# A change to a kernel

A Trainium2 kernel in raw Bass. Each change is traced through the code before it is run; then its result is given, and at the end why.

## The inputs

From the reference program:

~~~python
D_MODEL = 1024
BATCH = 1
SEQ = 512
DEPTH = 1
HEAD_DIM = 64
ATT_SLOTS = 8
DIL_PATTERNS = ((128, 1), (512, 4), (2048, 16))
N_DIL = 3
ATT_SUBHEADS = ATT_SLOTS * N_DIL
ATT_BLOCK = 128
ATT_Q = ATT_SUBHEADS * HEAD_DIM
ATT_KV = ATT_SLOTS * HEAD_DIM
ALIBI_MAX_EXP = 8.0
CONV_CH = 512
CONV_K = 31
MLSTM_HEADS = 4
MLSTM_DH = 128
MLSTM_W = MLSTM_HEADS * MLSTM_DH
MLSTM_CONV_K = 4
MLSTM_CHUNK = 128
N_BRANCH = 3
N_GROUPS_MOE = 4
EXPERTS_PER_GROUP = 8
N_EXPERTS = N_GROUPS_MOE * EXPERTS_PER_GROUP
TOP_K = 2
D_EXPERT = 256
MOE_BLOCK = 128
PLE_DIM = 256
EPS = 1e-6
SPLITS = (ATT_Q, ATT_KV, ATT_KV, 2 * CONV_CH, MLSTM_W, MLSTM_W, MLSTM_W, MLSTM_W,
          MLSTM_HEADS, MLSTM_HEADS, N_BRANCH * D_MODEL)
D_IN = sum(SPLITS)
SPLIT_IDX = tuple(int(c) for c in np.cumsum(SPLITS)[:-1])
kernel_name = "hybrid_dilated_conv_mlstm_hmoe"
~~~

The reference program's inputs, by name, type and shape:

~~~text
x: float32 [1, 512, 1024]
p: float32 [1, 1, 512, 256]
g_mix: float32 [1, 1024]
w_in: float32 [1, 1024, 8712]
conv_w: float32 [1, 31, 512]
conv_b: float32 [1, 512]
conv_ln_g: float32 [1, 512]
conv_ln_b: float32 [1, 512]
mlstm_conv_w: float32 [1, 4, 1024]
mlstm_conv_b: float32 [1, 1024]
mlstm_i_bias: float32 [1, 4]
mlstm_f_bias: float32 [1, 4]
w_br_att: float32 [1, 512, 1024]
w_br_conv: float32 [1, 512, 1024]
w_br_mlstm: float32 [1, 512, 1024]
w_out: float32 [1, 1024, 1024]
g_ffn: float32 [1, 1024]
w_router_g: float32 [1, 1024, 4]
b_router_g: float32 [1, 4]
w_router_e: float32 [1, 1024, 32]
b_router_e: float32 [1, 32]
w_exp_gate: float32 [1, 32, 1024, 256]
w_exp_up: float32 [1, 32, 1024, 256]
w_exp_down: float32 [1, 32, 256, 1024]
g_ple: float32 [1, 1024]
w_ple_gate: float32 [1, 1024, 1024]
w_ple_proj: float32 [1, 256, 1024]
g_final: float32 [1024]
~~~

## The kernel

This version passes the check below. Parts that the changes do not touch are left out, as marked.

~~~python
from contextlib import ExitStack
import numpy as np
import concourse.bass as bass
from concourse import mybir
F32 = mybir.dt.float32
F32R = mybir.dt.float32r
I32 = mybir.dt.int32
ALU = mybir.AluOpType
ACT = mybir.ActivationFunctionType
AXX = mybir.AxisListType.X
P = 128
D = 1024
SEQ = 512
T = SEQ // P
KD = D // P
# ... lines 16 to 23 left out
DH = 128
# ... lines 25 to 30 left out
M_AT = (0, 4 * P, 7 * P, 9 * P)
# ... lines 32 to 39 left out
RING = 7
# ... lines 41 to 43 left out
_C = {}
# ... lines 45 to 50 left out
    _at += _n
NCONST = _at
G_MIX, G_FFN, G_PLE, CONV_W, CONV_B, LN_G, LN_B, MCONV, EPS_COL, IF_BIAS, NCHAN = (
    0, 8, 16, 24, 148, 152, 156, 160, 200, 201, 202)
def constants():
    c = np.zeros((P, NCONST), np.float32)
    def put(name, value):
        at, n = _C[name]
        c[:, at:at + n] = value
    row, col = np.arange(P)[:, None], np.arange(P)[None, :]
    put("ident", row == col)
    put("upper", row < col)
    put("ones", 1.0)
    put("mean", 1.0 / CH)
    put("causal", np.where(row > col, BIG, 0.0))
    for name, dil, blocks in (("dist1", 1, 2), ("dist4", 4, 4), ("dist16", 16, 4)):
        d = row + (blocks - 1) * P - np.arange(blocks * P)[None, :]
        ok = (d >= 0) & (d % dil == 0) & (d <= dil * STEPS)
        put(name, np.where(ok, -d, -BIG))
    sel = np.zeros((P, 4, P))
    for h in range(4):
        sel[h, h] = 1.0
    put("sel", sel.reshape(P, 4 * P))
    put("rev32", NEXP - np.arange(NEXP)[None])
    put("iota48", np.arange(NBLK)[None])
    put("rev4", NGROUP - np.arange(NGROUP)[None])
    put("limit", BLK * np.arange(1, 8)[None])
    j = np.arange(1, 3 * SLOTS + 1, dtype=np.float32)
    slopes = (np.float32(2.0) ** (-np.float32(8.0) * j / np.float32(24))).reshape(3, SLOTS // 2, 2)
    put("slope", slopes.transpose(1, 2, 0).reshape(1, -1))
    k, t = np.divmod(np.arange(2 * T), T)
    ids = np.stack([t[None] * P + row, k[None] * SEQ + t[None] * P + row], 2)
    put("ids", (2 * ids - 2 * OUT_OF_RANGE).reshape(P, 4 * T))
    put("slot64", np.arange(P)[None] % BLK)
    put("nowhere", 2 * OUT_OF_RANGE + (row >= BLK))
    return c
def build(nc, x, consts, chan, g_mix, r_bias, g_final, w_cm, w_tm, w_if, w_gate, w_branch, w_out,
          w_router, w_expert, w_pg, w_pp, pT, out):
    normed = nc.dram_tensor("normed", [SEQ, D], F32, kind="Internal").ap()
    expert_rows = nc.dram_tensor("expert_rows", [2 * SEQ, D], F32, kind="Internal").ap()
    x2_rows = nc.dram_tensor("x2_rows", [SEQ, D], F32, kind="Internal").ap()
    bound_rows = nc.dram_tensor("bound_rows", [4 * SEQ], F32, kind="Internal").ap()
    with ExitStack() as ctx:
        offset_of = {}
        def sb(name, shape, dt=F32):
            offset_of[name] = -(-nc.sbuf_base // 32) * 32
            return ctx.enter_context(nc.sbuf_tensor(name, shape, dt))
        def sem(name):
            return ctx.enter_context(nc.semaphore(name))
        x_sb = sb("x_sb", [P, T, D])
        hT = sb("hT", [P, KD, SEQ])
        mT = sb("mT", [P, KD, SEQ])
# ... lines 103 to 109 stand in the diff
        hT_parts = parts_in("hT_parts", "hT", [P, KD, SEQ])
        mT_parts = parts_in("mT_parts", "mT", [P, KD, SEQ])
        low_parts = parts_in("low_parts", "arena", [P, 36 * 256], 48 * 256)
        y_low = parts_in("y_low", "yT", [P, 3, ROUNDS, SEQ])
        y_parts = parts_in("y_parts", "arena", [P, 32 * 256], 16 * 256)
        r_b = sb("r_b", [P, 36])
        small = sb("small", [P, 96])
        banks = [ctx.enter_context(nc.psum_tensor(f"bank{i}", [P, 512], F32)) for i in range(8)]
        PA, PB, S_1, S_4, S_16, TR, OUT, MM = banks
        def const(name, rows=P):
            at, n = _C[name]
            return cst[0:rows, at:at + n]
        ident, ones = const("ident"), const("ones")
        class Place:
            def __init__(self, kib, memory=arena):
                self.at = int(kib * 256)
                self.memory = memory
            def take(self, *shape):
# ... lines 128 to 134 stand in the diff
                                            **dict(zip(names, shape)))
                return piece
        pl = Place(0)
        bias = pl.take(2, 1280)
        bias_flat = arena[:, 0:2560]
        sc = pl.take(2, 1280)
        psm = pl.take(2, SEQ)
        pT_sb = pl.take(2, SEQ)
        oatt = pl.take(T, P)
        ypad = pl.take(CONV_K - 1 + SEQ)
        cacc = pl.take(2, SEQ)
        sgt = pl.take(SEQ)
        qT = pl.take(3, SEQ)
        kT = pl.take(SEQ)
        gone = pl.at
        wcm = Place(48).take(4, KD * P)
        wtm = Place(64).take(KD, 3 * P)
        assert gone <= 48 * 256, gone
        pl = Place(76)
        tmv = pl.take(T, 3 * P + 1)
        raw = pl.take(2, MCONV_K - 1 + SEQ)
        qk = pl.take(2, SEQ)
        sqk = pl.take(2, SEQ)
        mb = pl.take(4, SEQ)
        mbd = sqk[:, 0, :]
        wm = pl.take(1280)
# ... lines 161 to 167 stand in the diff
        gmix_row = Place(33).take(D)
        if_sum, forget, forget_log = (Place(10 + 2 * i).take(SEQ) for i in range(3))
        w_if_low = Place(64).take(KD, 36)
        wg = [Place(48).take(3, KD * P), Place(66).take(3, KD * P)]
        wb = [Place(60).take(3, 4 * P), Place(78).take(3, 4 * P)]
        wo = Place(84).take(KD, D)
        lnt = Place(66).take(ROUNDS, SEQ)
        sgl = Place(92).take(ROUNDS, SEQ)
        pl = Place(112)
        rst = pl.take(SEQ)
        lnr = pl.take(SEQ)
        sgm = Place(24).take(3, SEQ)
        merged_T = Place(0).take(KD, SEQ)
        yflat = yT[:, :, :, :].rearrange("p b r s -> p (b r s)")
        n2 = yflat[:, 0:T * D].rearrange("p (t d) -> p t d", t=T)
        ple_rows = [Place(at, memory).take(D) for at, memory in ((16, yflat), (20, yflat), (16, arena), (20, arena))]
        x_flat = x_sb[:, :, :].rearrange("p t d -> p (t d)")
# ... lines 185 to 190 stand in the diff
        work = cst[:, 5 * P:5 * P + 1792]
        xT = [work[:, b * 512:(b + 1) * 512].rearrange("p (k h s) -> p k h s", k=KD // 2, h=2) for b in range(2)]
        h_high, h_low = mT_parts, hT_parts
        wtm_high = x_parts[:, 0:3 * D].rearrange("p (k c) -> p k c", k=KD)
        w_if_high = x_parts[:, 0:KD * 36].rearrange("p (k c) -> p k c", k=KD)
        w_if_low_parts = Place(16, low_parts).take(KD, 36)
        cm_high = [cm_high_b, x_parts[:, 3 * D:4 * D]]
        gate_high = [x_parts[:, br * D:(br + 1) * D] for br in range(3)]
        wcm_low = Place(0, low_parts).take(4, KD * P)
        wtm_low = Place(16, low_parts).take(KD, 3 * P)
        wg_low = [Place(at, low_parts).take(3, KD * P) for at in (0, 18)]
        wb_low = [Place(at, low_parts).take(3, 4 * P) for at in (12, 30)]
        y_high = [Place(at, y_parts).take(ROUNDS, SEQ) for at in (14, 0, 22)]
        wb_high = [x_parts[:, 3 * D:3 * D + 512], x_parts[:, 3 * D + 512:4 * D], Place(30, y_parts).take(4 * P)]
        hx = [work[:, 1024 + b * P:1024 + (b + 1) * P].rearrange("p (j s) -> p j s", j=2) for b in range(2)]
        sgx = [work[:, 1280 + b * P:1280 + (b + 1) * P] for b in range(2)]
# ... lines 207 to 213 stand in the diff
        yk = [yk01[:, 0], yk01[:, 1], yk23[:, 0], yk23[:, 1]]
        gfin_sb = pl.take(D)
        turn_banks = ((PA, PB), (S_1, S_4), (S_16, TR), (OUT, MM))
        mflat = mT[:, :, :].rearrange("p k s -> p (k s)")
        xr = [mflat[:, b * 512:(b + 1) * 512] for b in range(ROWS)]
        yr = [mflat[:, (ROWS + b) * 512:(ROWS + b + 1) * 512] for b in range(ROWS)]
        normed_halves = normed.rearrange("s (h c) -> (s h) c", h=2)
        expert_halves = expert_rows.rearrange("s (h c) -> (s h) c", h=2)
        GU, HT, Y, HIT, HIT_WEIGHT, OVER_HIT = (MM, S_1), S_4, (OUT, S_16), PA, S_16, PB
        wr_sb = sb("wr_sb", [P, KD, 36])
        rl = sb("rl", [P, T, 36])
        le = sb("le", [P, T, NEXP])
        oh = sb("oh", [P, 2, T, NEXP])
        tmp = sb("tmp", [P, 8, NEXP])
        oh4 = sb("oh4", [P, T, NGROUP])
        k_swapped = nc.alloc_sbuf_tensor_at("k_swapped", [P, SEQ], F32, offset=offset_of["le"])
        t4 = sb("t4", [P, T, NGROUP])
        cc = sb("cc", [P, T + 1, NEXP])
        ov = sb("ov", [P, 3, NEXP])
        per = sb("per", [P, 12, 2, T])
        ctl = sb("ctl", [1, 16], I32)
        ctlf = sb("ctlf", [1, 16])
        table = sb("table", [P, 2, NBLK], I32)
        table_weight = sb("table_weight", [P, NBLK])
        gidx = sb("gidx", [P, 1, 1], I32)
        sidx = sb("sidx", [P, 1, 1], I32)
        entries_ids = mflat[:, 0:512].rearrange("p (a w e) -> p a w e", a=2 * T, w=2)
        entries_weight = mflat[:, 2048:2304].rearrange("p (a e) -> p a e", a=2 * T)
        slot_of = mflat[:, 2304:2816].rearrange("p (a j) -> p a j", a=2 * T)
        over_cmp = mflat[:, 2816:3040].rearrange("p (e m) -> p e m", m=7)
        over_slot = mflat[:, 3072:3584].rearrange("p (a j) -> p a j", a=2 * T)
        over_entries = mflat[:, 3584:3968].rearrange("p (a w b) -> p a w b", a=2 * T, w=3)
        over_column = mflat[:, 3968:4096].rearrange("p (a b) -> p a b", a=2 * T)
        over_ids = mflat[0:1, 3072:3072 + MAX_OVER * NEXP].rearrange("p (b e) -> p b e", e=NEXP)
        def logits_in(t):
            return TR[:, 256 + t * 36:256 + (t + 1) * 36] if t < T - 1 else MM[:, 0:36]
        def table_w(col):
            return table_weight[:, col:col + 1] if isinstance(col, int) else table_weight[:, bass.ds(col, 1)]
        ss, rr, ss2, rr2, ss3, rr3, ss4, rr4 = (small[:, 4 * i:4 * i + 4] for i in range(8))
        mx3 = small[:, 32:38].rearrange("p (b g) -> p b g", b=2)
        nmx = small[:, 38:40]
        den = small[:, 40:48]
        rden = small[:, 48:56]
        ucol = sb("ucol", [P, T, 4])
        ecol = sb("ecol", [P, T, 4])
        first_square, first_mean = small[:, 56:57], small[:, 57:58]
        slope_now = sb("slope_now", [P, 6])
        md = sb("md", [P, 2, T])
        x_loaded = [sem(f"x_loaded{t}") for t in range(T)]
        chan_loaded = sem("chan_loaded")
        ident_loaded = sem("ident_loaded")
        consts_loaded = sem("consts_loaded")
        w_if_loaded = sem("w_if_loaded")
        params_loaded = sem("params_loaded")
# ... lines 268 to 306 left out
        slope_ready = sem("slope_ready")
        bias_ready = sem("bias_ready")
        mbd_ready = sem("mbd_ready")
        scores_done = sem("scores_done")
        biased = sem("biased")
        negmax_ready = sem("negmax_ready")
        exps_done = sem("exps_done")
        pool_step = sem("pool_step")
        probs_ready = sem("probs_ready")
        probs_turned = sem("probs_turned")
        pt_ready = sem("pt_ready")
        pv_done = sem("pv_done")
        rden_ready = sem("rden_ready")
        att_out = sem("att_out")
        att_turned = sem("att_turned")
        m_scores = sem("m_scores")
        m_weights = sem("m_weights")
        m_weighted = sem("m_weighted")
        m_num = sem("m_num")
        sgo_ready = sem("sgo_ready")
        md_step = sem("md_step")
        ym_ready = sem("ym_ready")
        ym_turned = sem("ym_turned")
        y_ready = sem("y_ready")
        ln_mm = sem("ln_mm")
        ln_step = sem("ln_step")
        ln_act = sem("ln_act")
        yconv_ready = sem("yconv_ready")
        mw_loaded = [sem("mw_loaded0"), sem("mw_loaded1")]
        bw_loaded = [sem("bw_loaded0"), sem("bw_loaded1")]
        gate_open = sem("gate_open")
        gate_done = sem("gate_done")
        branch_done = sem("branch_done")
        gate_read = sem("gate_read")
        branch_read = sem("branch_read")
        merge_step = sem("merge_step")
        merged = sem("merged")
        wo_loaded = sem("wo_loaded")
        x2_mm = sem("x2_mm")
        x2_ready = sem("x2_ready")
        x2_squared = sem("x2_squared")
        n2_ready = sem("n2_ready")
        n2_stored = sem("n2_stored")
        x2_turned = sem("x2_turned")
        h2_ready = sem("h2_ready")
        last_mean_ready = sem("last_mean_ready")
        last_root_ready = sem("last_root_ready")
        logits_done = sem("logits_done")
        routed = sem("routed")
        slots_ready = sem("slots_ready")
        table_ready = sem("table_ready")
        pw_loaded = sem("pw_loaded")
# ... lines 359 to 364 stand in the diff
        xT_ready = sem("xT_ready")
        up_done = sem("up_done")
        gate_sig = sem("gate_sig")
        gate_mul = sem("gate_mul")
        h_swished = sem("h_swished")
        h_turned = sem("h_turned")
        hx_ready = sem("hx_ready")
        down_done = sem("down_done")
        y_scaled = sem("y_scaled")
        rows_scattered = [sem(f"rows_scattered{b}") for b in range(ROWS)]
        ov_w = sem("ov_w")
        ov_gathered = sem("ov_gathered")
        ov_all = sem("ov_all")
        rows_loaded = [sem(f"rows_loaded{t}") for t in range(T)]
        pg_loaded = [sem("pg_first_loaded"), sem("pg_second_loaded")]
        x3_ready = sem("x3_ready")
        x3_squared = sem("x3_squared")
        x3_rstd = sem("x3_rstd")
        x3_turned = sem("x3_turned")
        h3_split = sem("h3_split")
        pg_mm = sem("pg_mm")
        pg_sig = sem("pg_sig")
        x4_ready = sem("x4_ready")
        x4_squared = sem("x4_squared")
        out_ready = sem("out_ready")
        stored = sem("stored")
        N_PARAMS = 2
        TM_AFTER = 6
        CONV_IN_UNIT = (15, 18, 21, 23, 25, 27, 29, 30, 31)
        CONV_LAST_ROUND = (15, 20, 25, 29, 31, 31, 31, 31, 31)
        OVER_KNOWN = 10
        SCATTERED = NEXP // ROWS * 16
        CM_ORDER = 8
        PG_ROUNDED = ROUNDS * (CM_ORDER + 1) + 3 * KD
        MEMORY, ATTENTION = 0, 1
        takes_wait = sb("takes_wait", [1, 4])
        block = ctx.enter_context(nc.Block())
        @block.sync
        def _(sp):
            sp.dma_start(chn[:, :], chan).then_inc(chan_loaded, 16)
            for t in range(T):
                sp.dma_start(x_sb[:, t, :], x[t * P:(t + 1) * P, :]).then_inc(x_loaded[t], 16)
                if t == 0:
                    sp.dma_start(gmix_row, g_mix.partition_broadcast(P)).then_inc(gmix_loaded, 16)
                    sp.dma_start(cst[:, 0:P], consts[:, 0:P]).then_inc(ident_loaded, 16)
            def column_weights(r, n):
                sp.wait_ge(cm_done, r * CM_ORDER + n + 1)
                sp.dma_start(wcm[:, n % 4, :], w_cm[r, n, :, :]).then_inc(cm_loaded[n % 4], 16)
            column_weights(0, 0)
            sp.dma_start(w_if_low, w_if.rearrange("p (k c) -> p k c", k=KD)).then_inc(w_if_loaded, 16)
            for n in range(1, 4):
                column_weights(0, n)
            sp.dma_start(cst[:, P:], consts[:, P:]).then_inc(consts_loaded, 16)
            for dst, src in ((r_b[:, :], r_bias.partition_broadcast(P)), (wr_sb[:, :, :], w_router)):
                sp.dma_start(dst, src).then_inc(params_loaded, 16)
            def token_weights(r):
                sp.wait_ge(if_projected, 1)
                sp.dma_start(wtm, w_tm[r, :, :, :]).then_inc(tm_loaded, 16)
            column_weights(0, 4)
            token_weights(0)
            column_weights(0, 5)
            sp.wait_ge(prefix_ready, 6)
            sp.dma_start(bound_rows.rearrange("(h s) -> h s", h=4), rows[0:4, 2, :]).then_inc(bound_moved, 16)
            column_weights(0, 6)
            sp.wait_ge(bound_moved, 16)
            sp.dma_start(mb.rearrange("p h s -> p (h s)"), bound_rows.partition_broadcast(P)).then_inc(bound_moved, 16)
            column_weights(0, 7)
            for r in range(1, ROUNDS):
                for n in range(CM_ORDER):
                    column_weights(r, n)
                    if n == 4:
                        token_weights(r)
            def gate_weights(slot, dt):
                sp.dma_start(wg[slot], w_gate[dt, :, :, :]).then_inc(mw_loaded[slot], 16)
            def branch_weights(slot, dt):
                sp.dma_start(wb[slot], w_branch[dt, :, :, :]).then_inc(bw_loaded[slot], 16)
            def merge_weights(slot, dt):
                gate_weights(slot, dt)
                branch_weights(slot, dt)
            sp.wait_ge(cm_done, CM_CREDIT + ROUNDS * CM_ORDER)
            gate_weights(0, 0)
            sp.wait_ge(tm_done, ROUNDS * T)
            branch_weights(0, 0)
            sp.wait_ge(y_ready, FREE + 2 * ROUNDS)
            merge_weights(1, 1)
# ... lines 450 to 456 stand in the diff
                sp.wait_ge(branch_done, 3 * (dt + 1))
                merge_weights(dt % 2, dt + 2)
            sp.wait_ge(gate_done, 3 * KD)
            for t in range(T):
                sp.dma_start(x_sb[:, t, :], x[t * P:(t + 1) * P, :]).then_inc(x_loaded[t], 16)
            sp.wait_ge(merged, FREE + KD)
# ... lines 463 to 469 stand in the diff
                sp.dma_start(x2_rows[t * P:(t + 1) * P, :], x_sb[:, t, :]).then_inc(x2_spilled, 16)
                sp.wait_ge(n2_ready, t + 1)
                sp.dma_start(normed[t * P:(t + 1) * P, :], n2[:, t, :]).then_inc(n2_stored, 16)
            for t in range(T - 1):
                store_rows(t)
            sp.wait_ge(x2_spilled, (T - 1) * 16)
            sp.wait_ge(x2_squared, 2)
            sp.wait_ge(x2_turned, 4)
            down_weights(5)
            sp.wait_ge(x2_mm, 2 * T)
            up_weights(3)
            sp.wait_ge(x2_ready, 2 * T)
            sp.dma_start(x2_rows[(T - 1) * P:T * P, :], x_sb[:, T - 1, :]).then_inc(x2_spilled, 16)
# ... lines 483 to 490 stand in the diff
            sp.wait_ge(n2_stored, T * 16)
            up_weights(5)
            sp.wait_ge(x2_spilled, T * 16)
            sp.wait_ge(x2_turned, 2 * T)
            down_weights(6)
            for n in range(RING, NEXP):
                if n == RING:
                    sp.wait_ge(up_done, 1)
                    up_weights(n)
# ... lines 500 to 507 stand in the diff
            sp.wait_ge(down_done, 27)
            for t in range(2):
                x2_row_back(t)
            sp.dma_start(pg_w[0], w_pg[0, :, :]).then_inc(pg_loaded[0], 16)
            sp.wait_ge(up_done, 28)
            sp.dma_start(pple_w, w_pp).then_inc(pw_loaded, 16)
            sp.dma_start(p_in, pT).then_inc(pw_loaded, 16)
            sp.wait_ge(down_done, 29)
            sp.dma_start(pg_w[1], w_pg[1, :, :]).then_inc(pg_loaded[1], 16)
            for t in range(2, T):
                x2_row_back(t)
            sp.dma_start(gfin_sb, g_final.partition_broadcast(P)).then_inc(params_loaded, 16)
            sp.wait_ge(routed, 1)
            n_over = sp.value_load(ctl[0:1, 0:1], min_val=0, max_val=MAX_OVER)
            with sp.If(n_over > 0):
                with sp.Fori(0, MAX_OVER) as j:
                    with sp.If(j < n_over):
                        sp.wait_ge(down_done, NEXP + j)
                        e = sp.value_load(ctl[0:1, bass.ds(j + 1, 1)], min_val=0, max_val=NEXP - 1)
                        sp.dma_start(up_w[3], w_expert[e, :, 0:4096]).then_inc(ov_w, 16)
                        sp.dma_start(down_w[3], w_expert[e, :, 4096:6144]).then_inc(ov_w, 16)
            sp.wait_ge(ov_all, 1)
            for t in range(T):
                for k in range(2):
                    sp.dma_start(yk[t][:, k, :],
                                 expert_rows[k * SEQ + t * P:k * SEQ + (t + 1) * P, :]).then_inc(rows_loaded[t], 16)
            for t in range(T):
                for cols in (slice(0, D),) if t < T - 1 else (slice(0, 512), slice(512, D)):
                    sp.wait_ge(out_ready, t + 1 + (cols.start > 0))
                    sp.dma_start(out[t * P:(t + 1) * P, cols], x_sb[:, t, cols]).then_inc(stored, 16)
            sp.wait_ge(stored, (T + 1) * 16)
        @block.scalar
        def _(act):
            roots = [0]
            def root(dst, total, squared, count):
                roots[0] += 1
                act.wait_ge(squared, count)
                act.activation(dst, total, ACT.Sqrt, scale=1.0 / D, bias=chn[:, EPS_COL:EPS_COL + 1]).then_inc(rooted, 1)
            act.wait_ge(cell_set, 1)
            act.activation(small[:, 94:95], small[:, 94:95], ACT.Sqrt).then_inc(cell_set, 1)
            act.wait_ge(chan_loaded, 16)
            for t in range(T):
                act.wait_ge(x_loaded[t], 16)
                if t:
                    act.wait_ge(x_squared, t)
                act.activation(junk1, x_sb[:, t, :], ACT.Square, accum_out=ss[:, t:t + 1]).then_inc(x_squared, 1)
                if t < 2:
                    root(rr[:, t:t + 1], ss[:, t:t + 1], x_squared, t + 1)
            root(rr[:, 2:T], ss[:, 2:T], x_squared, T)
            def round_cm(r, n):
                act.wait_ge(cm_loaded[n % 4], (2 * r + n // 4 + 1) * 16)
# ... lines 559 to 639 left out
            def memory_weights(r, j):
                at, width = M_AT[j], (T - j) * P
                act.wait_ge(mbd_ready, r + 1)
                act.activation(wm[:, at:at + P], mbd[:, j * P:(j + 1) * P], ACT.Exp,
                               bias=ucol[:, j, r:r + 1], scale=-1.0).then_inc(m_weights, 1)
                if j < T - 1:
                    act.activation(wm[:, at + P:at + width], mb[:, r, (j + 1) * P:], ACT.Exp,
# ... lines 647 to 766 left out
            for t in range(T - 1):
                act.wait_ge(x2_ready, 2 * (t + 1))
                if t:
                    act.wait_ge(x2_squared, t)
                act.activation(junk2, x_sb[:, t, :], ACT.Square, accum_out=ss2[:, t:t + 1]).then_inc(x2_squared, 1)
                root(rr2[:, t:t + 1], ss2[:, t:t + 1], x2_squared, t + 1)
            for half, total in enumerate((first_square, ss2[:, T - 1:T])):
                cols = slice(half * 512, (half + 1) * 512)
                act.wait_ge(x2_ready, 2 * (T - 1) + half + 1)
                act.wait_ge(x2_squared, T - 1 + half)
                act.activation(junk2[:, cols], x_sb[:, T - 1, cols], ACT.Square, accum_out=total).then_inc(x2_squared, 1)
            act.wait_ge(x2_squared, T + 1)
            act.wait_ge(last_mean_ready, 1)
            act.activation(rr2[:, T - 1:T], ss2[:, T - 1:T], ACT.Sqrt, scale=1.0 / D, bias=first_mean).then_inc(rooted, 1)
# ... lines 781 to 792 left out
            def scale_rows(n, b2, slot, scattered):
                act.wait_ge(down_done, n + 1)
                if scattered is not None:
                    act.wait_ge(rows_scattered[slot], scattered)
                act.activation(yr[slot], Y[b2][:, :], ACT.Copy, scale=table_w(n)).then_inc(y_scaled, 1)
            act.wait_ge(table_ready, 2)
            def round_pg(k):
                b, part = k // 4, slice(k % 4 * D, (k % 4 + 1) * D)
# ... lines 801 to 816 left out
            act.wait_ge(down_done, 30)
# ... lines 818 to 837 left out
            for t in range(T):
# ... lines 839 to 843 left out
                act.activation(junk3, x_sb[:, t, :], ACT.Square, accum_out=ss3[:, t:t + 1]).then_inc(x3_squared, 1)
# ... lines 845 to 866 left out
            act.activation(sg6[:, 0, 512:D], x_sb[:, T - 1, 512:D], ACT.Square, accum_out=ss4[:, T - 1:T]).then_inc(x4_squared, 1)
            act.wait_ge(x4_squared, T + 1)
            act.wait_ge(x3_rstd, 2)
            act.activation(rr4[:, T - 1:T], ss4[:, T - 1:T], ACT.Sqrt, scale=1.0 / D, bias=first_mean).then_inc(rooted, 1)
        @block.tensor
        def _(pe):
# ... lines 873 to 1027 left out
            def memory_out(r):
                pe.wait_ge(negmax_ready, r * 8 + 8)
                pe.wait_ge(m_weighted, (r + 1) * T)
                for i in range(T):
                    bank, at = (S_1, S_4)[i // 2], (i % 2) * (DH + 1)
                    for j in range(i + 1):
                        q0 = M_AT[j] + (i - j) * P
                        last = mm(bank[:, at:at + DH + 1], wms[:, q0:q0 + P], tmv[:, j, 2 * P:3 * P + 1], j == 0, j == i)
# ... lines 1036 to 1079 left out
            def project(t, half, first=0, end=KD):
# ... lines 1081 to 1083 left out
                for k in range(first, end):
                    last = mm((PA, PB, S_1, S_4)[n % 4][:, :], merged_T[:, k, t * P:(t + 1) * P],
                              wo[:, k, half * 512:(half + 1) * 512], k == 0, k == KD - 1)
# ... lines 1087 to 1141 left out
            pe.wait_ge(picked, 2)
            mm(TR[:, 0:(T + 1) * NEXP], const("upper"), tmp[:, 0:T + 1, :], True, False)
            for q in range(T):
                last = mm(TR[:, (q + 1) * NEXP:(T + 1) * NEXP], ones,
                          tmp[:, q, :].unsqueeze(1).to_broadcast([P, T - q, NEXP]), False, q == T - 1)
            last.then_inc(routing_mm, 1)
            def by_slot(bank, at, slots, entries, a):
                for side in range(2):
                    last = mm(bank[side * BLK:(side + 1) * BLK, at], slots[:, a, :], entries, a == 0, a == 2 * T - 1)
                return last
            for a in range(2 * T):
                pe.wait_ge(slots_ready, a // T + 1)
                last = by_slot(HIT, slice(0, 2 * NEXP), slot_of, entries_ids[:, a, :, :], a)
            last.then_inc(routing_mm, 1)
            pe.wait_ge(slots_ready, 3)
            for a in range(2 * T):
                last = by_slot(HIT_WEIGHT, slice(0, NEXP), slot_of, entries_weight[:, a, :], a)
            last.then_inc(routing_mm, 1)
            def over_table():
                pe.wait_ge(slots_ready, 4)
                for a in range(2 * T):
                    last = by_slot(OVER_HIT, slice(0, 3 * OVER), over_slot, over_entries[:, a, :, :], a)
                last.then_inc(routing_mm, 1)
            def turn_block(n, slot, gathered, value, first=False):
                pe.wait_ge(gathered, value)
                if not first:
                    pe.wait_ge(xT_ready, n)
                for k in range(KD // 2):
                    last = pe.transpose(TR[:, k * P:(k + 1) * P], xr[slot][:, k * P:(k + 1) * P], ident)
                last.then_inc(rows_turned, 1)
            def up(n, b2, w, gu_free, between=None):
                pe.wait_ge(xT_ready, n + 1)
                gu_free()
                for k in range(KD):
                    if k == KD // 2 and between:
                        between()
                    for side in range(2):
                        last = mm(GU[b2][side * BLK:(side + 1) * BLK, 0:2 * P], xT[b2][:, k % 4, k // 4, :],
                                  w[:, k * 512 + side * 2 * P:k * 512 + (side + 1) * 2 * P], k == 0, k == KD - 1)
                last.then_inc(up_done, 1)
            def turn_hidden(n, b2):
                pe.wait_ge(h_swished, n + 1)
                pe.transpose(HT[:, 0:P], hs[b2], ident).then_inc(h_turned, 1)
            def down(n, b2, w, y_free):
                pe.wait_ge(hx_ready, n + 1)
                y_free()
                for j in range(2):
                    for side in range(2):
                        at = j * 1024 + side * 512
                        last = mm(Y[b2][side * BLK:(side + 1) * BLK, :], hx[b2][:, j, :], w[:, at:at + 512], j == 0, j == 1)
                last.then_inc(down_done, 1)
            def nothing():
# ... lines 1194 to 1202 stand in the diff
                    slot = (n + 1) % ROWS
                    turn_block(n + 1, slot, rows_gathered[slot], ((n + 1) // ROWS + 1) * 16)
                if n == 3:
                    over_table()
                if n:
                    expert_down(n - 1)
                if n == OVER_KNOWN:
                    pe.wait_ge(routed, 1)
                    n_over = pe.value_load(ctl[0:1, 0:1], min_val=0, max_val=MAX_OVER)
            turn_hidden(NEXP - 1, (NEXP - 1) % 2)
            expert_down(NEXP - 1)
            def ple(t):
                for half in range(2):
                    if t:
                        pe.wait_ge(ple_copied[half], t)
                    for k in range(2):
                        last = mm((PA, PB)[half][:, :], p_in[:, k, t * P:(t + 1) * P],
                                  pple_w[:, k, half * 512:(half + 1) * 512], k == 0, k == 1)
                    last.then_inc(ple_mm, 1)
            pe.wait_ge(pw_loaded, 32)
            for t in range(T):
                ple(t)
            with pe.If(n_over > 0):
                with pe.Fori(0, MAX_OVER) as j:
                    with pe.If(j < n_over):
                        turn_block(NEXP + j, 0, ov_gathered, (j + 1) * 16)
                        pe.wait_ge(ov_w, (j + 1) * 32)
                        up(NEXP + j, 0, up_w[3], lambda: pe.wait_ge(h_swished, NEXP + j))
                        turn_hidden(NEXP + j, 0)
                        down(NEXP + j, 0, down_w[3], lambda: pe.wait_ge(y_scaled, NEXP + j))
            pe.wait_ge(y_scaled, NEXP)
            turn_rows(0, x3_ready, 1, x3_turned, h3_split)
            for t in range(T):
                pe.wait_ge(h_rounded, KD + 2 * (t + 1))
                if t == 0:
                    pe.wait_ge(rounded, PG_ROUNDED + KD)
                for half in range(2):
                    n = 2 * t + half
                    if n >= 4:
                        pe.wait_ge(pg_sig, n - 3)
                    elif n < 2:
                        pe.wait_ge(ple_copied[n], T)
                    bank, tokens = (PA, PB, S_1, S_4)[n % 4], slice(t * P, (t + 1) * P)
                    def weights(parts, k):
                        at = (k % 4) * D + half * 512
                        return parts[k // 4][:, at:at + 512]
                    for k in range(KD):
                        mm(bank[:, :], h_high[:, k, tokens], weights(pg_high, k), k == 0, False)
                    if n == 1:
                        turn_rows(1, x3_ready, 2, x3_turned, h3_split)
                    if half == 0:
                        pe.wait_ge(h3_split, 2 * (t + 1))
# ... lines 1255 to 1264 left out
        def _(dve):
# ... lines 1266 to 1284 left out
            def rstd(root, total, done=None, offset=EPS):
                rooted_seen[0] += 1
                dve.wait_ge(rooted, rooted_seen[0])
                chain(dve.tensor_scalar(total, total, 1.0 / D, offset, ALU.mult, ALU.add))
# ... lines 1289 to 1396 left out
            def memory_rows(r):
# ... lines 1398 to 1411 left out
                for i in range(T):
                    at = (i % 2) * (DH + 1)
                    last = dve.scalar_tensor_tensor(ym[:, i, :], (S_1, S_4)[i // 2][:, at:at + DH], md[:, 1, i:i + 1],
# ... lines 1415 to 1430 left out
            def unit_bias(r, u):
# ... lines 1432 to 1439 left out
                for g, (bank, at, width, b0) in enumerate(((S_4, 0, n, 512 - n), (S_16, n, n, 1024 - n),
                                                           (S_1, 2 * n, near, 1280 - near))):
                    dve.tensor_tensor_reduce(out=sc[:, u % 2, at:at + width], in0=bank[:, 0:width],
# ... lines 1443 to 1448 left out
            def weigh_memory(r, j):
                dve.wait_ge(m_scores, r * T + j + 1)
                dve.wait_ge(m_weights, 7 * r + min(2 * (j + 1), 7))
                at, width = M_AT[j], (T - j) * P
                dve.tensor_tensor(wms[:, at:at + width], MM[:, 0:width], wm[:, at:at + width], ALU.mult)\
# ... lines 1454 to 1571 left out
            for t in range(T):
# ... lines 1573 to 1578 left out
                if t == T - 1:
                    h2_half(t, 0)
                    dve.wait_ge(x2_squared, T)
                    dve.tensor_scalar(first_mean, first_square, 1.0 / D, EPS, ALU.mult, ALU.add).then_inc(last_mean_ready, 1)
# ... lines 1583 to 1703 left out
            def pg_remainder(k):
                b, part = k // 4, slice(k % 4 * D, (k % 4 + 1) * D)
# ... lines 1706 to 1708 left out
            def ple_second_half(t):
                dve.wait_ge(ple_mm, 2 * t + 2)
                dve.tensor_copy(ple_rows[t][:, 512:D], PB[:, :]).then_inc(ple_copied[1], 1)
# ... lines 1712 to 1738 left out
            for t in range(T):
                if 1 <= t < T - 1:
                    h3_remainder(t + 1)
                for half in range(2):
# ... lines 1743 to 1749 left out
                    if t == T - 1 and half == 0:
                        dve.wait_ge(x4_squared, T)
                        dve.tensor_scalar(first_mean, first_square, 1.0 / D, EPS, ALU.mult, ALU.add).then_inc(x3_rstd, 1)
# ... lines 1753 to 1758 left out
                for cols in (slice(0, D),) if t < T - 1 else (slice(0, 512), slice(512, D)):
# ... lines 1760 to 1762 left out
        def _(pool):
# ... lines 1764 to 1766 left out
            for r in range(ROUNDS):
# ... lines 1768 to 1771 left out
                for s in range(2):
                    for g, (name, at, n) in enumerate((("dist1", 1024, 256), ("dist4", 0, 512), ("dist16", 512, 512))):
                        pool.tensor_scalar(bias[:, s, at:at + n], const(name),
# ... lines 1775 to 1806 left out
            for n in range(NEXP):
# ... lines 1808 to 1811 left out
                pool.wait_ge(y_scaled, n + 1)
# ... lines 1813 to 1818 left out
            with pool.If(n_over > 0):
                with pool.Fori(0, MAX_OVER) as j:
                    with pool.If(j < n_over):
# ... lines 1822 to 1826 left out
                        pool.wait_ge(y_scaled, NEXP + 1 + j)
# ... lines 1828 to 1834 left out
def layout(a):
# ... lines 1836 to 1838 left out
        return w.reshape(-1, P, w.shape[-1]).transpose(1, 0, 2)
    w = tiles(f("w_in"))
    cols = lambda at, n=P: w[:, :, at:at + n]
    swapped = lambda at: np.concatenate([cols(at + HEAD, HEAD), cols(at, HEAD)], -1)
    cm = [[(swapped if at == Q0 + 1024 else cols)(at + r * P)
           for at in (MQ0, MK0, CONV0 + CH, CONV0, Q0, Q0 + 512, Q0 + 1024, K0)] for r in range(ROUNDS)]
    w_if = np.zeros((P, KD, 36), np.float32)
    w_if[:, :, 0:4], w_if[:, :, 32:36] = cols(IF0, 4), cols(IF0 + 4, 4)
    tm = [np.concatenate([cols(V0 + r * P), cols(MO0 + r * P), cols(MV0 + r * P)], -1) for r in range(ROUNDS)]
    order = ((2, "w_br_mlstm"), (0, "w_br_att"), (1, "w_br_conv"))
    gate = [[cols(GATE0 + b * D + dt * P) for b, _ in order] for dt in range(KD)]
    branch = [[tiles(f(n))[:, :, dt * P:(dt + 1) * P] for _, n in order] for dt in range(KD)]
    per = lambda v: v.reshape(-1, P).T
    mw, mb_ = f("mlstm_conv_w"), f("mlstm_conv_b")
    chan = [per(f("g_mix")), per(f("g_ffn")), per(f("g_ple"))]
    chan += [f("conv_w")[:, r * P:(r + 1) * P].T for r in range(ROUNDS)]
    chan += [per(f("conv_b")), per(f("conv_ln_g")), per(f("conv_ln_b"))]
    for r in range(ROUNDS):
        q, k = slice(r * P, (r + 1) * P), slice(CH + r * P, CH + (r + 1) * P)
        chan += [mw[:, q].T, mw[:, k].T, mb_[q][:, None], mb_[k][:, None]]
    if_bias = np.zeros((P, 1), np.float32)
    if_bias[0:4, 0], if_bias[32:36, 0] = f("mlstm_i_bias"), f("mlstm_f_bias")
    chan += [np.full((P, 1), EPS, np.float32), if_bias]
    chan = np.concatenate(chan, 1)
    assert chan.shape == (P, NCHAN)
    gate_up = np.stack([f("w_exp_gate"), f("w_exp_up")], 2).reshape(NEXP, KD, P, 2, 2, P)
    experts = np.concatenate([
        gate_up.transpose(0, 2, 1, 4, 3, 5).reshape(NEXP, P, -1),
        f("w_exp_down").reshape(NEXP, 2, P, D).transpose(0, 2, 1, 3).reshape(NEXP, P, -1)], -1)
    return {k: c(v) for k, v in {
        "x": a["x"][0],
        "consts": constants(),
        "chan": chan,
        "g_mix": f("g_mix"),
        "r_bias": np.concatenate([f("b_router_g"), f("b_router_e")]),
        "g_final": a["g_final"],
        "w_cm": np.stack([np.stack(x) for x in cm]).reshape(ROUNDS, 8, P, KD * P),
        "w_tm": np.stack(tm),
        "w_if": w_if.reshape(P, -1),
        "w_gate": np.stack([np.stack(x, 1) for x in gate]).reshape(KD, P, 3, KD * P),
        "w_branch": np.stack([np.stack(x, 1) for x in branch]).reshape(KD, P, 3, 4 * P),
        "w_out": tiles(f("w_out")),
        "w_router": tiles(np.concatenate([f("w_router_g"), f("w_router_e")], -1)),
        "w_expert": experts,
        "w_pg": tiles(f("w_ple_gate")).reshape(P, 2, -1).transpose(1, 0, 2),
        "w_pp": tiles(f("w_ple_proj")),
        "pT": tiles(f("p")[0].T),
    }.items()}
def kernel(**inputs):
    import numpy as _np
    import concourse.bacc as _bacc
    from concourse import mybir as _mybir
# ... lines 1891 to 1897 stand in the diff
    build(nc, *args)
    r = _run(nc, [{f"in_{n}": v for n, v in arrays.items()}], core_ids=[0])
    return r.results[0]["out_0"].reshape(1, SEQ, D)
~~~

## The check

Each version is built for the chip and then run in the instruction-level simulator with its race detector on. The run must end, and the outputs must be finite and agree with the reference within bounds. A version can fail by a data race, a semaphore race, a deadlock, NaN or inf, wrong values, a read of memory that it has not written, or a refusal by the build. The simulator fills memory that was never written with NaN and refuses most reads of bytes that still belong to an earlier tile. The race detector takes semaphore waits and drains, with what follows from them, as order. Queue order serves between TensorE's matmuls and transposes, except in the row-tile case below; on another engine it does not order a compute instruction's write after an earlier compute instruction's read, whatever the distance. It also counts as data races, when nothing orders them, two engines on one PSUM bank and 32-partition quadrant, reads included; two matmuls from different row tiles of one tiling mode into one bank and quadrant; and two Pool instructions in which different Q7 cores both read or both write the same 16 partitions, the cores being counted from each operand's start partition. A wait on an engine's compute instruction covers its earlier compute instructions. Most reads of SBUF or PSUM bytes last written under another tensor's name are refused, padding included.

## Change 1, to the kernel above

~~~diff
--- before.py
+++ after.py
@@ -103,7 +103,7 @@
         cst = sb("cst", [P, NCONST])
         chn = sb("chn", [P, NCHAN])
         yT = sb("yT", [P, 3, ROUNDS, SEQ])
-        arena = sb("arena", [P, 116 * 256])
+        arena = sb("arena", [P, 128 * 256])
         def parts_in(name, tensor, shape, skip=0):
             return nc.alloc_sbuf_tensor_at(name, shape, F32R, offset=offset_of[tensor] + 4 * skip)
         x_parts = parts_in("x_parts", "x_sb", [P, T * D])
@@ -128,7 +128,7 @@
                 n = int(np.prod(shape))
                 piece = self.memory[:, self.at:self.at + n]
                 self.at += n
-                assert self.at <= 116 * 256
+                assert self.at <= 128 * 256
                 names = "abc"[:len(shape)]
                 if len(shape) > 1:
                     piece = piece.rearrange(f"p ({' '.join(names)}) -> p {' '.join(names)}",
@@ -161,7 +161,7 @@
         wms = wm
         ym = pl.take(T, P)
         sgo = pl.take(T, P)
-        assert pl.at + KD * P <= 116 * 256
+        assert pl.at + KD * P <= 128 * 256
         cm_high_b = parts_in("cm_high_b", "arena", [P, KD * P], -(-pl.at // 8) * 8)[:, :]
         rows = Place(20).take(5, SEQ)
         xn = Place(4).take(T, D)
@@ -185,6 +185,9 @@
         hT_flat = hT[:, :, :].rearrange("p k s -> p (k s)")
         up_w = [Place(16 + 24 * b).take(4096) for b in range(4)] + [Place(0).take(4096), yflat[:, 0:4096], hT_flat]
         down_w = [Place(32 + 24 * b).take(2048) for b in range(4)] + [yflat[:, 4096:6144], x_flat[:, 0:2 * D], x_flat[:, 2 * D:4 * D]]
+        early_down = Place(116).take(2048)
+        def down_of(n):
+            return early_down if n == RING else down_w[n % RING]
         pg_w = [Place(0).take(4096), Place(24).take(4096)]
         pg_low = [parts_in("pg_low0", "arena", [P, 4096])[:, :], parts_in("pg_low1", "arena", [P, 4096], 24 * 256)[:, :]]
         pg_high = [parts_in("pg_high0", "yT", [P, 4096])[:, :], parts_in("pg_high1", "arena", [P, 4096], 40 * 256)[:, :]]
@@ -207,7 +210,7 @@
         hs = [work[:, 1536 + b * P:1536 + (b + 1) * P] for b in range(2)]
         pple_w = hT_flat[:, 0:2 * D].rearrange("p (k d) -> p k d", k=2)
         p_in = hT_flat[:, 2 * D:2 * D + 2 * SEQ].rearrange("p (k s) -> p k s", k=2)
-        junk1, junk2, junk3 = bias_flat[:, 0:D], Place(80).take(D), Place(72).take(D)
+        junk1, junk2, junk3 = bias_flat[:, 0:D], Place(124).take(D), Place(72).take(D)
         sg6 = Place(76).take(2, D)
         pl = Place(96)
         yk01, yk23 = pl.take(2, 2, D), Place(56).take(2, 2, D)
@@ -359,6 +362,7 @@
         ple_mm = sem("ple_mm")
         ple_copied = [sem("ple_first_half_copied"), sem("ple_second_half_copied")]
         we_loaded = [sem(f"we_loaded{b}") for b in range(RING)]
+        early_loaded = sem("early_loaded")
         idx_copied = sem("idx_copied")
         rows_gathered = [sem(f"rows_gathered{b}") for b in range(ROWS)]
         rows_turned = sem("rows_turned")
@@ -450,7 +454,7 @@
             def up_weights(n):
                 sp.dma_start(up_w[n % RING], w_expert[n, :, 0:4096]).then_inc(we_loaded[n % RING], 16)
             def down_weights(n):
-                sp.dma_start(down_w[n % RING], w_expert[n, :, 4096:6144]).then_inc(we_loaded[n % RING], 16)
+                sp.dma_start(down_of(n), w_expert[n, :, 4096:6144]).then_inc(early_loaded if n == RING else we_loaded[n % RING], 16)
             sp.wait_ge(yconv_ready, ROUNDS)
             sp.dma_start(wo, w_out).then_inc(wo_loaded, 16)
             for dt in range(KD - 2):
@@ -463,7 +467,9 @@
             for n in range(2):
                 up_weights(n)
                 down_weights(n)
+            down_weights(RING)
             up_weights(2)
+            down_weights(2)
             down_weights(4)
             def store_rows(t):
                 sp.wait_ge(x2_ready, 2 * (t + 1))
@@ -483,8 +489,6 @@
             down_weights(3)
             sp.wait_ge(n2_ready, T)
             sp.dma_start(normed[(T - 1) * P:T * P, :], n2[:, T - 1, :]).then_inc(n2_stored, 16)
-            sp.wait_ge(x2_squared, T + 1)
-            down_weights(2)
             up_weights(4)
             sp.wait_ge(logits_done, T)
             up_weights(6)
@@ -500,8 +504,9 @@
                 if n + 1 < NEXP:
                     sp.wait_ge(up_done, n + 2 - RING)
                     up_weights(n + 1)
-                sp.wait_ge(down_done, n + 1 - RING)
-                down_weights(n)
+                if n > RING:
+                    sp.wait_ge(down_done, n + 1 - RING)
+                    down_weights(n)
             def x2_row_back(t):
                 sp.dma_start(x_sb[:, t, :], x2_rows[t * P:(t + 1) * P, :]).then_inc(rows_loaded[t], 16)
             sp.wait_ge(up_done, 26)
@@ -1194,9 +1199,11 @@
                 pass
             turn_block(0, 0, rows_gathered[0], 16, first=True)
             def expert_down(n):
-                down(n, n % 2, down_w[n % RING], nothing if n < 2 else lambda: pe.wait_ge(y_scaled, n - 1))
+                if n == RING:
+                    pe.wait_ge(early_loaded, 16)
+                down(n, n % 2, down_of(n), nothing if n < 2 else lambda: pe.wait_ge(y_scaled, n - 1))
             for n in range(NEXP):
-                pe.wait_ge(we_loaded[n % RING], (n // RING + 1) * 32)
+                pe.wait_ge(we_loaded[n % RING], (n // RING + 1) * 32 - (16 if n % RING == 0 and n else 0))
                 up(n, n % 2, up_w[n % RING], nothing if n < 2 else lambda: pe.wait_ge(h_swished, n - 1),
                    between=(lambda: turn_hidden(n - 1, (n - 1) % 2)) if n else None)
                 if n + 1 < NEXP:
@@ -1891,7 +1898,7 @@
     from concourse.bass_utils import run_bass_kernel_spmd as _run
     a = {k: _np.asarray(v) for k, v in inputs.items()}
     arrays = layout(a)
-    nc = _bacc.Bacc("TRN2", target_bir_lowering=False, num_devices=1)
+    nc = _bacc.Bacc("TRN2", target_bir_lowering=False, num_devices=1, dynamic_dma_scratch_size=4096)
     args = [nc.dram_tensor(f"in_{n}", v.shape, _mybir.dt.from_np(v.dtype), kind="ExternalInput").ap()
             for n, v in arrays.items()]
     args.append(nc.dram_tensor("out_0", (SEQ, D), F32, kind="ExternalOutput").ap())
~~~

### Trace

1. The diff in order, without judgement.
 - `arena` grows from 116 to 128 KiB per partition.
 - The `Place` assert and the `pl.at + KD * P` assert follow it.
 - `early_down = Place(116).take(2048)` and `down_of(n)` are added, for expert 7 (RING = 7).
 - `junk2` moves from KiB 80 to KiB 124.
 - Semaphore `early_loaded` is added.
 - `down_weights` uses `down_of(n)` and increments `early_loaded` for n == 7.
 - After `merged`, SP now issues `down_weights(RING)` and `down_weights(2)` early.
 - The later `sp.wait_ge(x2_squared, T + 1)` and its `down_weights(2)` are removed.
 - The ring loop skips its down load and wait for n == 7.
 - PE waits on `early_loaded`, and its `we_loaded` thresholds drop by 16 for n = 7, 14, 21, 28.
 - `Bacc` gets `dynamic_dma_scratch_size=4096`.

2. Space. Does the larger arena fit?
 - Big tensors: `x_sb` 16384, `hT` 16384, `mT` 16384, `yT` 24576 and `arena` 131072 make 204800 bytes.
 - `cst`: five 128-column blocks (640), dist blocks 1280, `sel` 512, then 32 + 48 + 4 + 7 + 24 + 16 + 128 + 1 = 260. That is 2692 floats, 10768 bytes, 10784 padded to 32. The 48 is taken from the name `iota48`, since NBLK is in left-out lines.
 - `chn`: 202 floats, 832 padded.
 - Small ones, padded: `r_b` 160, `small` 384, `wr_sb` 1152, `rl` 576, `le` 512, `oh` 1024, `tmp` 1024, `oh4` 64, `t4` 64, `cc` 640, `ov` 384, `per` 384, `ctl` 64, `ctlf` 64, `table` 384, `table_weight` 192, `gidx` and `sidx` 64, `ucol` and `ecol` 128, `slope_now`, `md` and `takes_wait` 96. These sum to 7360.
 - Total: 204800 + 10784 + 832 + 7360 = 223776.
 - The Trainium skill's SBUF page gives 224 KiB active less 16 KiB of descriptor scratch. With 4096 bytes of scratch the limit would be about 225,100 bytes (229376 - 4096, less small reserves), leaving about 1,300 bytes. It fits if the option counts bytes per partition, which its default size suggests.

3. Does the smaller scratch starve Pool's DMAs? The visible row moves index at most 128 rows of 2 KiB. The Pool lines are left out, so nothing is established against it.

4. Who else uses KiB 116 to 128?
 - Every old piece was bounded by 116: `rst` and `lnr` are at 112 to 116, `gfin_sb` at 112 to 116, and `wo` ends at 84 + 32 = 116.
 - `cm_high_b` starts at the end of the `Place(76)` run: 19456 + 1540 + 1030 + 1024 + 1024 + 2048 + 1280 + 512 + 512 = 28426, rounded to 28432. Its end, 29456, is below 29696.
 - `early_down` is 29696 to 31744 and `junk2` is 31744 to 32768. They do not meet each other or anything older. The early load of expert 7's down weights is safe on space.

5. Semaphore counts for slot 0.
 - n = 0: up and down give 32, and PE waits for 32.
 - n = 7: only the up load adds to `we_loaded[0]`, giving 48. PE waits for 2 * 32 - 16 = 48.
 - n = 14: 80 against 96 - 16 = 80. n = 21: 112 against 112. n = 28: 144 against 144.
 - Slot 1 at n = 8: 64 against 64.
 - `up_weights(14)` is issued at loop n = 13 after `up_done >= 8`, so PE's wait for 48 has already passed and that increment cannot meet it.
 - `early_loaded` gets one 16, and `expert_down(7)` waits for it. Closed.

6. Ring loop by hand.
 - n = 7: `up_done >= 1`, `up_weights(7)`, then `up_done >= 2`, `up_weights(8)`; no down load.
 - n = 8: `up_done >= 3`, `up_weights(9)`, then `down_done >= 2`, `down_weights(8)` into `down_w[1]`, last read by expert 1.
 - n = 14: `down_done >= 8`, and `down_w[0]` was last read by expert 0.
 - n = 31: no up load, `down_done >= 25`, and slot 3 was last read by expert 24. Closed.

7. `junk2` at its new place. It is only written by the Square activations, whose waits on `x2_squared` remain. Nothing in the printed lines reads those bytes. The move takes the ACT writes off KiB 80 to 84, which removes one reason for the old `x2_squared` wait. Was it the only reason?

8. The early `down_weights(2)`. Its destination is `down_w[2] = Place(32 + 48).take(2048)`, KiB 80 to 88, arena floats 20480 to 22528.
 - `wo = Place(84).take(KD, D)` is 8 * 1024 floats, KiB 84 to 116, floats 21504 to 29696.
 - The two share floats 21504 to 22528. That is exactly `wo[:, 0, :]`, all 1024 columns.
 - The writer `sp.dma_start(wo, w_out)` is issued much earlier, and PE reads those bytes in `project`: `wo[:, k, half * 512:(half + 1) * 512]` with k = 0.

9. Could all k = 0 reads be over when SP reaches the new line?
 - SP's last wait before it is `sp.wait_ge(merged, FREE + KD)`. Between them stand only loads 0, 1, RING and `up_weights(2)`, none with a wait.
 - `project` uses `(PA, PB, S_1, S_4)[n % 4]` over eight outputs, t = 0 to 3 with two halves. The `first`/`end` arguments could let the first four outputs read k = 0 before merging ends.
 - The fifth output, t = 2 half 0, reuses PA with `k == 0` starting a new sum. Output 0 must be finished first, and it needs `merged_T[:, 7]`, the last merged tile.
 - So the k = 0 matmuls of outputs 4 to 7 come after the event that releases SP, and nothing makes the DMA wait for them.

10. Checking that against the old order. The old `down_weights(2)` stood after `sp.wait_ge(x2_mm, 2 * T)` and after `x2_squared >= T + 1`, both of which imply that all projections are done. `up_weights(3)` (KiB 88 to 104), also over `wo`, still waits for `x2_mm >= 2 * T`. The new call has no such wait.
 - PE's first use of `down_w[2]`, behind `we_loaded[2]`, comes far later and orders nothing here.
 - The Trainium skill's DMA page says that engines finish independently and that only a semaphore wait orders dependent work. Being queued behind the other loads therefore gives no protection.

11. Neighbouring early loads.
 - `down_weights(4)` goes to `yflat[:, 4096:6144]`, outside `n2` at 0 to 4096, and is unchanged.
 - `up_weights(2)` covers KiB 64 to 80, below `wo`.
 - `early_down` is clear by step 4.
 Only `down_weights(2)` overlaps live bytes.

12. Ranking. The build most likely succeeds: space is tight but fits, and the counts balance. The DMA into KiB 84 to 88 and PE's reads of `wo[:, 0, :]` for the last four outputs are unordered on every schedule. If the weights land first, x2 would also be wrong, but the race detector should report the overlap before any comparison. The forecast is a data race between SP's `w_expert[2]` down load and the output projection.

Verdict before the run: it fails with a data race (chance of passing: 3 in 100).

### Result

The version failed with a data race.

~~~text
RaceCondition: Single-core race (core 0)
WRITE(arena) without proper synchronization with prior op READ(arena) which is PE instruction #2433, but this WRITE is only synchronized with PE instructions through #2432. The current op is SDMA packets on HWDGE queue of SP (qSPDynamicHW) engines 0,1,2,3,4,5,6,7,8,9,10,11,12,13,14,15 (#76 on engine 0).
Prior Instruction I-4290 :  PE Matmult wait:S[params_loaded]>=32 out=[dt.float32@bank0_set:[[512, 128], [1, 512]]] in=[dt.float32@arena_set+21504:[[32768, 128], [1, 512]], dt.float32@arena_set:[[32768, 128], [1, 128]]] start_tensor_calc=True stop_tensor_calc=False tile_size=(128, 128) tile_position=(0, 0) 
Current Instruction I-190 :  SP DMACopy out=[dt.float32@arena_set+20480:[[32768, 128], [1, 2048]]] in=[dt.float32@in_w_expert_set+1576960:[[6144, 128], [1, 2048]]] queue=qSPDynamicHW mode=Copy oob_is_err=True cce_op=AluOpType.bypass single_packet=False ant_dge_precooked=True  update:S[we_loaded2]+=16
~~~

## Trying a fix

Steps 8 to 10 found it: DMA I-190 writes 20480 to 22528, and PE #2433 reads `wo[:, 0, 0:512]` at 21504, here for output 0. `down_weights(2)` needs `x2_mm >= 2 * T`, which SP already awaits before `up_weights(3)`; the call belongs there.

~~~diff
--- before.py
+++ after.py
@@ -470,5 +470,4 @@
             down_weights(RING)
             up_weights(2)
-            down_weights(2)
             down_weights(4)
             def store_rows(t):
@@ -484,4 +483,5 @@
             down_weights(5)
             sp.wait_ge(x2_mm, 2 * T)
+            down_weights(2)
             up_weights(3)
             sp.wait_ge(x2_ready, 2 * T)
~~~

`x2_mm >= 2 * T` puts every read of `wo` before the load, and `junk2` no longer lies there. `we_loaded[2]` still gets 32 before expert 2. The removed `x2_squared` wait also protected `x_sb` from `down_weights(6)`; `n2_ready >= T` likely implies it through the last root. The smaller descriptor scratch and that left-out link are the remaining risks, both modest. Chance of passing: 87 in 100.

The patched version passed the check.

The pass confirms that the wait on `x2_mm` orders the load of expert 2's down weights after the reads of `wo`; the patched version was not run on a chip. It cures the fault. Given up is that load's issue before the row stores, though it still comes earlier than before the change. A line directly after `up_weights(3)` would have the same order. The forecast's link from `n2_ready` rested on left-out lines.

## Why change 1 failed

A write into overlaid bytes must be ordered after their earlier reads and writes; the message names such a read. Before the change `sp.wait_ge(x2_mm, 2 * T)` gave that order for `wo`, and `sp.wait_ge(x2_squared, T + 1)` gave it for the old `junk2`. A chip can be harmed: the Trainium skill's DMA page says that a DMA's semaphore waits are made on the issuing sequencer before dispatch, and SP makes none for these PE reads, so expert weights may land in `wo` before it is read. How often was not run.

The trace in hindsight. The verdict was right. Steps 8 to 10 decided it and hold. The counts agree on recounting: 223776 bytes against about 225,100, the `we_loaded[0]` waits 48, 80, 112 and 144, and the `Place(76)` end 28426.

Step 9 left open that the first four outputs read k = 0 before merging ends. The message shows the very first one, t = 0 half 0, already uncovered, so the race is wider than the four outputs named in step 12.

The results also settle that the build accepts the space with the 4096 scratch, and the patched version passed with that scratch. Step 2 took NBLK and the scratch unit on a guess, and steps 3 and 9 met left-out lines. No second fault showed.

To carry over. When a weight load is moved ahead of its waits, compute the float range of its destination and compare it with every overlaid buffer that may still be read or written. The removed waits may have guarded a second tenant besides the one that was relocated, as `wo` beside `junk2` here.
